# A change to a kernel

A Trainium2 kernel in Tile. Each change is traced through the code before it is run; then its result is given, and at the end why.

## The inputs

From the reference program:

~~~python
D_MODEL = 1024
BATCH = 1
SEQ = 512
DEPTH = 1
DEC_BATCH = 8
DEC_SEQ = 4
PAST_LEN = 4096
PAGE_SIZE = 128
D_CONV = D_MODEL
CONV_K = 31
D_RNN = 5 * D_MODEL // 4
RNN_HEADS = 16
RNN_HEAD_DIM = D_RNN // RNN_HEADS
RNN_CONV_K = 4
RG_C = 8.0
D_FF = 4 * D_MODEL
D_PLE = 256
LN_EPS = 1e-5
DN_ALPHA = (2.0 * DEPTH) ** 0.25
DN_BETA = (8.0 * DEPTH) ** -0.25
OFF_A_VAL = 0
OFF_A_GATE = OFF_A_VAL + D_CONV
OFF_B_X = OFF_A_GATE + D_CONV
OFF_B_GATE = OFF_B_X + D_RNN
OFF_G_A = OFF_B_GATE + D_RNN
OFF_G_B = OFF_G_A + D_MODEL
D_IN = OFF_G_B + D_MODEL
kernel_name = 'conformer_rglru_hybrid_step'
~~~

The reference program's inputs, by name, type and shape:

~~~text
x_prompt: float32 [1, 512, 1024]
x_sample: float32 [8, 4, 1024]
state_conv_a: float32 [1, 8, 30, 1024]
state_conv_b: float32 [1, 8, 3, 1280]
state_h: float32 [1, 8, 1280]
p_prompt: float32 [1, 1, 512, 256]
p_sample: float32 [1, 8, 4, 256]
w_in: float32 [1, 1024, 6656]
w_dw_a: float32 [1, 31, 1024]
b_dw_a: float32 [1, 1024]
ln_a_g: float32 [1, 1024]
ln_a_b: float32 [1, 1024]
w_proj_a: float32 [1, 1024, 1024]
w_dw_b: float32 [1, 4, 1280]
b_dw_b: float32 [1, 1280]
w_rg_a: float32 [1, 16, 80, 80]
b_rg_a: float32 [1, 16, 80]
w_rg_x: float32 [1, 16, 80, 80]
b_rg_x: float32 [1, 16, 80]
rg_lam: float32 [1, 1280]
w_proj_b: float32 [1, 1280, 1024]
w_out: float32 [1, 1024, 1024]
ln1_g: float32 [1, 1024]
ln1_b: float32 [1, 1024]
w_ff1: float32 [1, 1024, 4096]
w_ff2: float32 [1, 4096, 1024]
w_ple_gate: float32 [1, 1024, 1024]
w_ple_proj: float32 [1, 256, 1024]
ln2_g: float32 [1, 1024]
ln2_b: float32 [1, 1024]
~~~

## The kernel

This version passes the check below.

~~~python
from collections import deque
from contextlib import ExitStack
import concourse.bass as bass
import concourse.tile as tile
from concourse import mybir
from concourse.masks import make_identity
from concourse._compat import with_exitstack
F32 = mybir.dt.float32
F32R = mybir.dt.float32r
AF = mybir.ActivationFunctionType
OP = mybir.AluOpType
AX = mybir.AxisListType
P = 128
SEQ, NB, NS = 512, 8, 4
T = SEQ + NB * NS
D, DR, DFF, DPLE = 1024, 1280, 4096, 256
HEADS, HD = 16, 80
CK, RK = 31, 4
EPS = 1e-5
ALPHA = 2.0 ** 0.25
PB = 256
HALVES = ((256, 288), (0, 256))
SLOTS = 71
RAW_BUFS = 3
SPLIT_BUFS = 4
LOAD_AHEAD = 4
HI_AHEAD = 3
LO_AHEAD = 2
LEAD = 1.0
CONV_DUE = 7
CB_DUE = 1
LNA_DUE = 2
RG0_DUE = 8
ROOTS_AFTER = (0, 1)
ORDER = "a0 a1 a2 a3 x0 x1 x2 g0 g1 g2 r0 x3 x4 g3 g4 r1 b0 b1 b2 b3 c0 c1 c2 c3 p0 p1 p2 p3 q0 q1 q2 q3"
_PAR_A = ("b_dw_a", "ln_a_g", "ln_a_b", "ln1_g", "ln1_b")
_PAR_R = ("w_dw_b", "b_dw_b", "b_rg_a", "b_rg_x", "rg_lam", "state_h")
SPAN = (32, 112, 32, 112, 32)
RG_MOVES = (((1, 0, 80, 48),),
            ((0, 0, 0, 32), (2, 0, 112, 16)),
            ((1, 48, 0, 64), (3, 0, 64, 64)),
            ((2, 16, 0, 16), (4, 0, 96, 32)),
            ((3, 64, 0, 48),))
RG_COLS = (0, 896, 1280)
INF = float("inf")
def tname(x):
    return x.tensor.name
def width(ap):
    n = 1
    for d in ap.shape[1:]:
        n *= d
    return n
class Clocks:
    STEP = 0.13
    SETS = {AF.Sigmoid: 1, AF.Exp: 2, AF.Tanh: 2, AF.Sqrt: 3, AF.Gelu_apprx_tanh: 4}
    def __init__(self):
        self.t = dict.fromkeys("TVSGD", 0.0)
        self.ready, self.used, self.rings = {}, {}, {}
        self.set = None
        self.dma = 0.0
        self.end = 0.0
    def ring(self, tag, tile_, bufs):
        r = self.rings.setdefault(tag, [])
        if len(r) >= bufs:
            self.used[tname(tile_)] = self.used.get(r[-bufs], 0.0) + self.STEP
        r.append(tname(tile_))
    def cost(self, e, name, out, args, kw):
        n = width(out)
        if e == "T":
            return 0.23 if name == "transpose" else n / 2400.0
        if e == "V":
            if name == "tensor_reduce":
                n = width(args[0])
            rate = {"reciprocal": 6.4, "tensor_copy": 0.55, "tensor_scalar": 0.5, "memset": 0.02}.get(name, 1.04)
            return (0.02 if name == "memset" else 0.08) + n * rate / 1000.0
        if e == "S":
            t = 0.085 + 0.85 * n / 1000.0 + 0.095 * sum(hasattr(kw.get(k), "tensor") for k in ("bias", "scale"))
            new = self.SETS.get(args[1])
            if new and new != self.set:
                self.set = new
                t += 1.3
            return t
        return 0.11 + n * (2.2 if name in ("tensor_mul", "tensor_add") else 1.0) / 1000.0
    def op(self, e, name, out, args, kw):
        ins = [a for a in list(args) + list(kw.values()) if hasattr(a, "tensor")]
        o = tname(out)
        start = max([self.t[e], self.used.get(o, 0.0) if e != "T" or kw.get("start") or name == "transpose" else 0.0]
                    + [self.ready.get(tname(a), 0.0) for a in ins])
        if e == "D":
            self.t["D"] = start + 0.47
            self.dma = max(self.dma, start + 1.1) + width(out) * out.shape[0] * 4 / 360e3
            end = self.dma + 0.9
        else:
            end = self.t[e] = start + self.cost(e, name, out, args, kw)
        self.ready[o] = end + self.STEP
        for a in ins + [out]:
            self.used[tname(a)] = max(self.used.get(tname(a), 0.0), end)
        self.end = max(self.end, end)
class Engine:
    def __init__(self, clocks, key, eng):
        self.clocks, self.key, self.eng = clocks, key, eng
    def __getattr__(self, name):
        fn = getattr(self.eng, name)
        def call(out, *args, **kw):
            self.clocks.op(self.key, name, out, args, kw)
            return fn(out, *args, **kw)
        return call
@with_exitstack
def tile_hybrid_step(ctx: ExitStack, tc: tile.TileContext, I, O):
    nc = tc.nc
    ctx.enter_context(tc.manual_schedule())
    cpool = ctx.enter_context(tc.tile_pool(name="const", bufs=1))
    apool = ctx.enter_context(tc.tile_pool(name="act", bufs=SLOTS))
    wpool = ctx.enter_context(tc.tile_pool(name="wts", bufs=1))
    ppool = ctx.enter_context(tc.tile_pool(name="psum", bufs=1, space=bass.MemoryType.PSUM))
    def act(name, dt=F32):
        return apool.tile([P, T], dt, tag="act", name=name)
    def mm_psum(name):
        ps = ppool.tile([P, 1024], F32, tag="mm", name=name, bufs=3)
        clocks.ring("mm", ps, 3)
        return ps
    def misc_psum(name):
        ps = ppool.tile([P, 512], F32, tag="misc", name=name, bufs=2)
        clocks.ring("misc", ps, 2)
        return ps
    def tok(ps):
        return ps[:, PB:PB + T]
    def tokh(ps, h):
        o, n = HALVES[h]
        return ps[:, PB + o:PB + o + n]
    def cols(t, h):
        o, n = HALVES[h]
        return t[:, o:o + n]
    clocks = Clocks()
    TE, V, S, G, DMA = (Engine(clocks, k, e) for k, e in
                        zip("TVSGD", (nc.tensor, nc.vector, nc.scalar, nc.gpsimd, nc.sync)))
    ident = cpool.tile([P, P], F32, name="ident")
    make_identity(nc, ident)
    ones = cpool.tile([P, P], F32R, name="ones")
    eps_t = cpool.tile([P, 1], F32, name="eps_t")
    G.memset(eps_t, EPS)
    ones_f = cpool.tile([P, P], F32, name="ones_f")
    G.memset(ones_f, 1.0 / D)
    S.activation(ones, ones_f, AF.Copy)
    specs = []
    def w_spec(w, row0, nk, col0, ncol):
        src = w[row0:row0 + nk * P, col0:col0 + ncol].rearrange("(k p) m -> p k m", p=P)
        def load(raw):
            DMA.dma_start(raw[:, :nk * ncol].rearrange("p (k m) -> p k m", k=nk), src)
        specs.append((load, nk * ncol))
    def rg_spec(g, gate_, part):
        src = I["w_rg"][g, gate_, :, RG_COLS[part]:RG_COLS[part + 1]]
        n = RG_COLS[part + 1] - RG_COLS[part]
        if part:
            stacked.add(len(specs))
        specs.append((lambda raw: DMA.dma_start(raw[:, :n], src), n))
    raws, his, splits, held, fast, stacked = {}, {}, {}, set(), set(), set()
    state = {"next": 0, "loaded": 0, "hi": 0, "lo": 0, "done": 0}
    def load_raw():
        j = state["loaded"]
        raws[j] = wpool.tile([P, 1024], F32, tag="raw", name=f"raw{j}", bufs=RAW_BUFS)
        clocks.ring("raw", raws[j], RAW_BUFS)
        specs[j][0](raws[j])
        state["loaded"] += 1
    def parts(j, tag):
        if j in held:
            return [act(f"{tag}{j}_{i}", F32R)[:, :512] for i in range(2)]
        t = wpool.tile([P, 1024], F32R, tag=tag, name=f"{tag}{j}", bufs=SPLIT_BUFS)
        clocks.ring(tag, t, SPLIT_BUFS)
        return [t[:, :specs[j][1]]]
    def pieces(j, ts):
        w = specs[j][1] // len(ts)
        return [(t, raws[j][:, i * w:i * w + w]) for i, t in enumerate(ts)]
    def split_hi():
        j = state["hi"]
        his[j] = parts(j, "hi")
        for t, raw in pieces(j, his[j]):
            S.activation(t, raw, AF.Copy)
        state["hi"] += 1
    def split_lo():
        j = state["lo"]
        if j in stacked:
            hi = his.pop(j)
            rows = slice(64, 96)
            V.tensor_sub(hi[0][rows], raws[j][rows, :specs[j][1]], hi[0][rows].bitcast(F32))
            raws.pop(j)
            splits[j] = (hi, None)
            state["lo"] += 1
            return
        lo, hi = parts(j, "lo"), his.pop(j)
        for (t, raw), th_ in zip(pieces(j, lo), hi):
            V.tensor_sub(t, raw, th_.bitcast(F32))
        raws.pop(j)
        splits[j] = (hi, lo)
        state["lo"] += 1
    def in_buffers(j):
        return j - sum(1 for k in held if k < j)
    def may_split(j):
        return j in held or in_buffers(j) < in_buffers(state["done"]) + SPLIT_BUFS
    def stream(e, i):
        more = 2 if i in fast else 0
        if e == "D":
            j = state["loaded"]
            if j < len(specs) and j <= i + LOAD_AHEAD + more and j < state["lo"] + RAW_BUFS:
                return 0.0, load_raw
        if e == "S":
            j = state["hi"]
            if j < state["loaded"] and j <= i + HI_AHEAD + more and may_split(j):
                return clocks.ready[tname(raws[j])], split_hi
        if e == "V":
            j = state["lo"]
            if j < state["hi"] and j <= i + LO_AHEAD + more:
                return clocks.ready[tname(his[j][-1])], split_lo
        return None
    def next_chunk():
        i = state["next"]
        need(i)
        while state["lo"] <= i:
            for e in "DSV":
                it = stream(e, i)
                if it:
                    it[1]()
        state["next"] += 1
        fill()
        return splits.pop(i)
    def done(n=1):
        state["done"] += n
        fill()
    beside = []
    count = [0]
    class Seq:
        def __init__(self, prio, steps, due):
            self.prio, self.steps, self.due = prio, deque(steps), INF if due is None else due
            self.ready, self.last = 0.0, count[0]
        def when(self):
            r = self.ready
            for d in self.steps[0][2:]:
                r = max(r, d() if callable(d) else clocks.ready.get(tname(d), INF))
            return r
        def step(self):
            clocks.end = 0.0
            self.steps.popleft()[1]()
            count[0] += 1
            self.ready, self.last = clocks.end + clocks.STEP, count[0]
            if not self.steps:
                beside.remove(self)
    def put(prio, steps, due=None):
        count[0] += 1
        beside.append(Seq(prio, steps, due))
    def need(chunk):
        while True:
            q = [it for it in beside if it.due <= chunk]
            if not q:
                return
            it = min(q, key=lambda s_: (s_.when(), s_.prio, s_.last))
            assert it.when() < INF
            it.step()
    def fill():
        horizon = clocks.t["T"] + LEAD
        moved = True
        while moved:
            moved = False
            for e in "DSVGT":
                while clocks.t[e] < horizon:
                    now = clocks.t[e]
                    it = stream(e, state["next"] - 1)
                    if it and it[0] <= now:
                        it[1]()
                        moved = True
                        continue
                    best = None
                    for sq_ in beside:
                        if sq_.steps[0][0] == e:
                            w = sq_.when()
                            if w <= now:
                                k = (0, sq_.prio, sq_.last)
                            elif w < horizon and e != "T":
                                k = (1, w, sq_.prio)
                            else:
                                continue
                            if best is None or k < best[0]:
                                best = (k, sq_.step)
                    if it and it[0] < horizon and (best is None or (best[0][0] and it[0] <= best[0][1])):
                        best = (None, it[1])
                    if best is None:
                        break
                    best[1]()
                    moved = True
                    if e == "T":
                        break
    def mm(ps, w, c0, a, start, stop, halves=(0, 1), rows=P):
        passes = ((w[0], a[0]), (w[0], a[1]), (w[1], a[0])) if len(a) > 1 else ((w[0], a[0]),)
        for pi, (ww, aa) in enumerate(passes):
            c = c0 % 512 if len(ww) > 1 else c0
            for h in halves:
                TE.matmul(tokh(ps, h), ww[c0 // 512 if len(ww) > 1 else 0][:rows, c:c + P],
                                 cols(aa, h)[:rows], start=start and pi == 0, stop=stop and pi == len(passes) - 1)
    def plan(w, rows, col0, npair):
        for p in range(npair):
            for r in range(0, rows, 4 * P):
                w_spec(w, r, min(4, (rows - r) // P), col0 + 256 * p, 256)
    def pair(acts, mt0, evac, nkt=None):
        nkt = nkt or len(acts)
        pss = [mm_psum(f"ps{state['next']}_{j}") for j in range(2)]
        for k0 in range(0, nkt, 4):
            w = next_chunk()
            nk = min(4, nkt - k0)
            for j in range(2):
                for k in range(nk):
                    mm(pss[j], w, k * 256 + j * P, acts[k0 + k], k0 + k == 0, k0 + k == nkt - 1)
                    fill()
                if k0 + nk == nkt:
                    evac(mt0 + j, pss[j], None)
            state["done"] += 1
    def by_halves(acts, mt0, nmt, evac, between=None):
        nkt = len(acts)
        chunks = []
        nch = nkt // 4
        for h in range(2):
            for j in range(nmt):
                if h == 0 and j % 2 == 0:
                    for _ in range(nch):
                        chunks.append(next_chunk())
                ps = mm_psum(f"psq{state['next']}_{h}_{j}")
                for k in range(nkt):
                    mm(ps, chunks[(j // 2) * nch + k // 4], (k % 4) * 256 + (j % 2) * P, acts[k],
                       k == 0, k == nkt - 1, halves=(h,))
                    fill()
                evac(mt0 + j, ps, h)
                if h == 1 and j % 2:
                    done(nch)
                if between is not None:
                    between(h, j)
    def split_later(prio, src, name, done_, due, *deps):
        hi, lo = [], []
        def first():
            hi.append(act(name + "h", F32R))
            S.activation(hi[0], src, AF.Copy)
        def second():
            lo.append(act(name + "l", F32R))
            V.tensor_sub(lo[0], src, hi[0].bitcast(F32))
            done_((hi[0], lo[0]))
        put(prio, [("S", first) + deps, ("V", second)], due)
    def split_act(src, name, hi_eng=None, lo_eng=None):
        hi, lo = act(name + "h", F32R), act(name + "l", F32R)
        S.activation(hi, src, AF.Copy)
        (lo_eng or V).tensor_sub(lo, src, hi.bitcast(F32))
        return hi, lo
    w_in = I["w_in"][0]
    def plan_a(p):
        plan(w_in, D, 1024 + 256 * p, 1)
        plan(w_in, D, 256 * p, 1)
    def plan_rg(g):
        for gate_ in range(2):
            for part in range(2):
                rg_spec(g, gate_, part)
    PLANS = {"a": plan_a, "x": lambda p: plan(w_in, D, 2048 + 256 * p, 1), "g": lambda p: plan(w_in, D, 3328 + 256 * p, 1),
             "r": plan_rg, "b": lambda p: plan(w_in, D, 5632 + 256 * p, 1),
             "c": lambda p: plan(w_in, D, 4608 + 256 * p, 1),
             "p": lambda p: plan(I["w_proj_b"][0], DR, 256 * p, 1),
             "q": lambda p: plan(I["w_proj_a"][0], D, 256 * p, 1)}
    AT = {}
    for step in ORDER.split():
        AT[step] = len(specs)
        PLANS[step[0]](int(step[1]))
    RG_AT, PROJ_B, PROJ_A = (AT["r0"], AT["r1"]), AT["p0"], AT["q0"]
    OUT_AT = len(specs)
    plan(I["w_out"][0], D, 0, 4)
    held.update(range(OUT_AT + 4, OUT_AT + 10))
    fast.update(range(OUT_AT + 2, OUT_AT + 16))
    for j in range(2):
        w_spec(I["w_ple_proj"][0], 0, 2, 512 * j, 512)
    held.update(range(len(specs) + 4, len(specs) + 8))
    plan(I["w_ple_gate"][0], D, 0, 4)
    ff_order = [(1, 0), (1, 1), (2, 0), (1, 2), (2, 1), (1, 3), (2, 2), (2, 3)]
    for kind, q in ff_order:
        if kind == 1:
            plan(I["w_ff1"][0], D, 1024 * q, 4)
        else:
            for p in range(4):
                for r in range(2):
                    w_spec(I["w_ff2"][0], 1024 * q + 512 * r, 4, 256 * p, 256)
    held.update(range(len(specs) - 4, len(specs)))
    x = []
    x_raw = {}
    def load_x(cts):
        for ct in cts:
            x_raw[ct] = act(f"xr{ct}")
            DMA.dma_start(x_raw[ct], I["x"][P * ct:P * ct + P])
    def split_x(cts):
        for ct in cts:
            x.append(split_act(x_raw.pop(ct), f"x{ct}"))
    load_x([0])
    load_raw()
    load_x(range(1, 4))
    load_raw()
    load_x(range(4, 8))
    load_raw()
    split_hi()
    split_x([0])
    split_lo()
    split_x(range(1, 4))
    split_hi()
    split_lo()
    split_x(range(4, 8))
    names_a = _PAR_A
    NA = CK + len(names_a)
    par_a = cpool.tile([P, NA, 8], F32, name="par_a")
    ctx_a = [apool.tile([P, 2, NB, CK - 1 + NS], F32, tag="act", name=f"ctx_a{j}") for j in range(4)]
    R_OFF = {"w_dw_b": 24, "b_dw_b": 28, "b_rg_a": 29, "b_rg_x": 30, "rg_lam": 31, "state_h": 32}
    NR_ = 40
    par_r = cpool.tile([P, NR_, 10], F32, name="par_r")
    ctx_b = cpool.tile([P, 10, NB, RK - 1 + NS], F32, name="ctx_b")
    c2 = cpool.tile([P, 10], F32, name="c2")
    nc4 = cpool.tile([P, 10], F32, name="nc4")
    hl = cpool.tile([P, 10, 1 + NB], F32, name="hl")
    def A(name, ct):
        j = CK + names_a.index(name)
        return par_a[:, j, ct:ct + 1]
    def R(name, ct, k=0):
        j = R_OFF[name] + k
        return par_r[:, j, ct:ct + 1]
    stage = {}
    def load_params():
        for t, n in ((par_a, "par_a"), (par_r, "par_r")):
            DMA.dma_start(t, I[n])
    def load_states():
        for j in range(4):
            stage[j] = act(f"sst{j}")
            DMA.dma_start(stage[j][:, :2 * NB * (CK - 1)].rearrange("p (c r) -> p c r", c=2),
                              I["state_a"][:, 2 * j:2 * j + 2])
    def place_states():
        G.tensor_copy(ctx_b[:, :, :, 0:RK - 1], par_r[:, 0:24, :].rearrange("p (b r) c -> p c b r", r=RK - 1))
        for j in range(4):
            S.activation(ctx_a[j][:, :, :, 0:CK - 1],
                         stage[j][:, :2 * NB * (CK - 1)].rearrange("p (c b r) -> p c b r", c=2, r=CK - 1), AF.Copy)
    def param_math():
        lam = par_r[:, R_OFF["rg_lam"], :]
        def small(n):
            return cpool.tile([P, 10], F32, name=n)
        nl, al, e, d, z, z2, s = (small(n) for n in ("nl", "al", "e", "d", "z", "z2", "s"))
        V.tensor_scalar(nl, lam, -1.0, None, op0=OP.mult)
        V.tensor_max(al, lam, nl)
        S.activation(e, al, AF.Exp, scale=-1.0)
        V.tensor_scalar(d, e, 2.0, None, op0=OP.add)
        V.reciprocal(d, d)
        V.tensor_mul(z, e, d)
        V.tensor_mul(z2, z, z)
        V.tensor_scalar(s, z2, 1.0 / 19.0, 1.0 / 17.0, op0=OP.mult, op1=OP.add)
        for k in (15, 13, 11, 9, 7, 5, 3, 1):
            V.tensor_mul(s, s, z2)
            V.tensor_scalar(s, s, 1.0 / k, None, op0=OP.add)
        V.tensor_mul(s, s, z)
        V.tensor_scalar(nl, nl, 0.0, None, op0=OP.max)
        V.scalar_tensor_tensor(s, s, 2.0, nl, op0=OP.mult, op1=OP.add)
        V.tensor_scalar(c2, s, 4.0, None, op0=OP.mult)
        V.tensor_scalar(nc4, s, -8.0, None, op0=OP.mult)
    class Norm:
        def __init__(self, name, tiles, total):
            self.n, self.t, self.total = name, tiles, total
            self.mu, self.rs = {}, {}
            self.v = None
            self.s2 = None
            self.sq = {}
        def prep_hi(self, src, h):
            if self.s2 is None:
                self.s2 = (act(self.n + "sh", F32R), act(self.n + "sl", F32R))
            S.activation(cols(self.s2[0], h), cols(src, h), AF.Copy)
        def prep_lo(self, src, h):
            V.tensor_sub(cols(self.s2[1], h), cols(src, h), cols(self.s2[0], h).bitcast(F32))
        def mean_prep(self, h):
            self.prep_hi(self.total, h)
            self.prep_lo(self.total, h)
        def _mm(self, pair_, h, nm):
            ps = misc_psum(self.n + nm + str(h))
            o, n = HALVES[h]
            for i in range(2):
                TE.matmul(ps[:, :n], ones, cols(pair_[i], h), start=i == 0, stop=i == 1)
            return ps[:, :n]
        def mean_mm(self, h):
            self.mu[h] = self._mm(self.s2, h, "mu")
        def center(self, h, ct):
            if self.v is None:
                self.v = act(self.n + "v")
            d = cols(self.t[ct], h)
            V.tensor_sub(d, d, self.mu[h])
            if ct == 0:
                S.activation(cols(self.v, h), d, AF.Square)
            else:
                if (ct, "sq") not in self.sq:
                    self.sq[ct, "sq"] = act(f"{self.n}sq{ct}")
                S.activation(cols(self.sq[ct, "sq"], h), d, AF.Square)
        def add_sq(self, h, ct):
            if ct:
                V.tensor_add(cols(self.v, h), cols(self.v, h), cols(self.sq[ct, "sq"], h))
        def var_prep(self, h):
            self.prep_hi(self.v, h)
            self.prep_lo(self.v, h)
        def var_mm(self, h):
            ps = self._mm(self.s2, h, "va")
            S.activation(cols(self.v, h), ps, AF.Sqrt, bias=eps_t)
            V.reciprocal(cols(self.v, h), cols(self.v, h))
        def norm(self, h, ct, eng=None):
            d = cols(self.t[ct], h)
            (eng or V).tensor_mul(d, d, cols(self.v, h))
    sg, u, ca = [None] * 8, [None] * 8, [None] * 8
    sum_a = [None]
    out_a = {}
    todo = []
    def evac_gate_a(mt, ps, h):
        sg[mt] = act(f"sg{mt}")
        S.activation(sg[mt], tok(ps), AF.Sigmoid)
    def evac_val_a(mt, ps, h):
        u[mt] = act(f"u{mt}")
        V.tensor_mul(u[mt], tok(ps), sg[mt])
        sg[mt] = None
        G.tensor_copy(st_u[:, mt, :], u[mt][:, SEQ - (CK - 1):SEQ])
        G.tensor_copy(ctx_a[mt // 2][:, mt % 2, :, CK - 1:], u[mt][:, SEQ:].rearrange("p (b t) -> p b t", t=NS))
        todo.append(mt)
        if mt > 1:
            while todo:
                queue_conv_a(todo.pop(0))
    def queue_conv_a(ct):
        def wk(k):
            return par_a[:, k, ct:ct + 1]
        prod = {}
        def products():
            for t in range(NS):
                if t % 2 == 0:
                    prod[t // 2] = apool.tile([P, NB, 2, CK], F32, tag="act", name=f"prod{ct}_{t}")
                G.tensor_mul(prod[t // 2][:, :, t % 2, :], ctx_a[ct // 2][:, ct % 2, :, t:t + CK],
                             par_a[:, 0:CK, ct].unsqueeze(1).to_broadcast([P, NB, CK]))
        def reduce(t):
            cv = conv_s[:, ct, :].rearrange("p (b t) -> p b t", t=NS)
            V.tensor_reduce(cv[:, :, 2 * t:2 * t + 2], prod[t], op=OP.add, axis=AX.X)
        def first():
            ca[ct] = act(f"ca{ct}")
            S.activation(ca[ct][:, :SEQ], u[ct][:, :SEQ], AF.Identity, scale=wk(CK - 1), bias=A("b_dw_a", ct))
            S.activation(ca[ct][:, SEQ:], conv_s[:, ct, :], AF.Identity, bias=A("b_dw_a", ct))
        def tap(k):
            s = CK - 1 - k
            V.scalar_tensor_tensor(ca[ct][:, s:SEQ], u[ct][:, :SEQ - s], wk(k), ca[ct][:, s:SEQ],
                                   op0=OP.mult, op1=OP.add)
        def last():
            if sum_a[0] is None:
                sum_a[0] = act("sum_a")
                G.tensor_copy(sum_a[0], ca[ct])
            else:
                G.tensor_add(sum_a[0], sum_a[0], ca[ct])
        turn = lambda: 0.0 if len(summed) >= ct // 2 * 2 - 1 else INF
        steps = [("G", products, turn), ("V", lambda: reduce(0)), ("V", lambda: reduce(1)), ("S", first)]
        steps += [("V", lambda k=k: tap(k)) for k in range(CK - 1)]
        put(3 + 0.1 * (ct // 2), steps + [("G", last)] + [("V", lambda: summed.append(ct))],
            PROJ_A - CONV_DUE)
    summed = []
    conv_s = cpool.tile([P, 8, NB * NS], F32, name="conv_s")
    st_u = cpool.tile([P, 8, CK - 1], F32, name="st_u")
    def store_a():
        DMA.dma_start(O[2], st_u)
        for j in range(4):
            DMA.dma_start(O[5][:, 2 * j:2 * j + 2], ctx_a[j])
    load_params()
    load_raw()
    load_states()
    load_raw()
    def run_a(p):
        pair(x, 2 * p, evac_gate_a)
        pair(x, 2 * p, evac_val_a)
        if p == 0:
            place_states()
            param_math()
            while todo:
                queue_conv_a(todo.pop(0))
        if p == 3:
            put(5, [("D", store_a, st_u, *ctx_a)])
    bx, cb, cbs, gate, hb = [None] * 10, [None] * 10, [None] * 10, [None] * 10, [None] * 10
    def evac_bx(mt, ps, h):
        bx[mt] = act(f"bx{mt}")
        S.activation(bx[mt], tok(ps), AF.Copy)
        G.tensor_copy(ctx_b[:, mt, :, RK - 1:], bx[mt][:, SEQ:].rearrange("p (b t) -> p b t", t=NS))
        G.tensor_copy(tb[:, mt, :], bx[mt][:, SEQ - 3:SEQ])
        conv_b(mt)
        if mt % 2:
            conv_b_sample(mt - 1)
            for ct in (mt - 1, mt):
                put(1 + 0.01 * ct, [("V", lambda k=k, ct=ct: conv_tap_b(ct, k)) for k in range(RK - 1)]
                    + [("S", lambda ct=ct: split_hi_cb(ct), cb[ct]), ("V", lambda ct=ct: split_lo_cb(ct)),
                       ("D", lambda ct=ct: move_rows(ct))], RG_AT[ct // 5] - CB_DUE)
    spans = {}
    def move_rows(ct):
        b0 = ct // 5 * 5
        for m, d, r, n in RG_MOVES[ct - b0]:
            k = b0 + m
            if k not in spans:
                spans[k] = tuple(act(f"span{k}_{i}", F32R) for i in range(1 if SPAN[m] == 32 else 2))
            to = [(0, 0), (1, 0)] if len(spans[k]) > 1 else [(0, 0), (0, 32), (0, 64)]
            for i, (t, o) in enumerate(to):
                DMA.dma_start(spans[k][t][o + d:o + d + n].bitcast(F32), cbs[ct][i % 2][r:r + n].bitcast(F32))
    def split_hi_cb(ct):
        cbs[ct] = (act(f"cb{ct}h", F32R), act(f"cb{ct}l", F32R))
        S.activation(cbs[ct][0], cb[ct], AF.Copy)
    def split_lo_cb(ct):
        V.tensor_sub(cbs[ct][1], cb[ct], cbs[ct][0].bitcast(F32))
    def conv_tap_b(ct, k):
        s = RK - 1 - k
        V.scalar_tensor_tensor(cb[ct][:, s:SEQ], bx[ct][:, :SEQ - s], par_r[:, R_OFF["w_dw_b"] + k, ct:ct + 1], cb[ct][:, s:SEQ],
                               op0=OP.mult, op1=OP.add)
    def conv_b(ct):
        cb[ct] = act(f"cb{ct}")
        S.activation(cb[ct][:, :SEQ], bx[ct][:, :SEQ], AF.Identity, scale=R("w_dw_b", ct, RK - 1),
                     bias=R("b_dw_b", ct))
    def conv_b_sample(c0):
        ws = R_OFF["w_dw_b"]
        acc_, t = (cpool.tile([P, 2, NB, NS], F32, tag=f"cbs{i}", name=f"cbs{i}_{c0}", bufs=1) for i in range(2))
        for k in range(RK):
            w = par_r[:, ws + k, c0:c0 + 2].unsqueeze(2).unsqueeze(3).to_broadcast([P, 2, NB, NS])
            G.tensor_mul(t if k else acc_, ctx_b[:, c0:c0 + 2, :, k:k + NS], w)
            if k:
                G.tensor_add(acc_, acc_, t)
        for j in range(2):
            G.tensor_scalar(cb[c0 + j][:, SEQ:].rearrange("p (b t) -> p b t", t=NS), acc_[:, j], R("b_dw_b", c0 + j),
                            None, op0=OP.add)
    tb = cpool.tile([P, 10, RK - 1], F32, name="tb")
    def store_b():
        DMA.dma_start(O[3], tb)
        DMA.dma_start(O[6], ctx_b)
    def evac_bgate(mt, ps, h):
        gate[mt] = act(f"gate{mt}")
        S.activation(gate[mt], tok(ps), AF.Gelu_apprx_tanh)
    th, sq, aa, gg = ([None] * 10 for _ in range(4))
    def rg_group(g):
        b0 = 5 * g
        def prod(mt, w, isx):
            ps = mm_psum(f"rg{g}_{mt}_{isx}")
            ct = b0 + mt
            mm(ps, w[0], P * mt, cbs[ct], True, False)
            if mt % 2:
                mm(ps, w[0], 640 + P * (mt // 2), spans[ct], False, True, rows=112)
            else:
                mm(ps, w[1], P * (mt // 2), spans[ct], False, True, rows=96)
            if not isx:
                th[ct] = act(f"th{ct}")
                S.activation(th[ct], tok(ps), AF.Sigmoid, bias=R("b_rg_a", ct))
            else:
                gg[ct] = act(f"gg{ct}")
                S.activation(gg[ct], tok(ps), AF.Sigmoid, bias=R("b_rg_x", ct))
                G.tensor_mul(gg[ct], gg[ct], cb[ct])
            fill()
        def decay_act(mt):
            ct = b0 + mt
            aa[ct] = act(f"aa{ct}")
            S.activation(aa[ct], th[ct], AF.Exp, scale=nc4[:, ct:ct + 1])
            S.activation(th[ct], th[ct], AF.Tanh, scale=c2[:, ct:ct + 1])
        def roots(mt):
            ct = b0 + mt
            sq[ct] = act(f"sq{ct}")
            S.activation(sq[ct], th[ct], AF.Sqrt)
        def scan(mt):
            ct = b0 + mt
            t8 = cpool.tile([P, NB], F32, tag="t8", name=f"t8_{ct}", bufs=2)
            a0 = aa[ct][:, SEQ::NS]
            def last():
                V.tensor_tensor_scan(sq[ct], aa[ct], gg[ct], 0.0, op0=OP.mult, op1=OP.add)
                G.tensor_copy(hl[:, ct, :], sq[ct][:, SEQ - 1::NS])
                G.tensor_mul(gate[ct], gate[ct], sq[ct])
            def part(p):
                if p == 0:
                    hb[ct] = (act(f"hb{ct}h", F32R), act(f"hb{ct}l", F32R))
                    S.activation(hb[ct][0], gate[ct], AF.Copy)
                else:
                    V.tensor_sub(hb[ct][1], gate[ct], hb[ct][0].bitcast(F32))
            fns = [
                lambda: V.scalar_tensor_tensor(aa[ct], aa[ct], 1.0, th[ct], op0=OP.add, op1=OP.mult),
                lambda: V.scalar_tensor_tensor(sq[ct], aa[ct], -2.0, sq[ct], op0=OP.add, op1=OP.mult),
                lambda: V.memset(sq[ct][:, 0:1], -1.0),
                lambda: V.tensor_scalar(aa[ct], aa[ct], -1.0, 1.0, op0=OP.mult, op1=OP.add),
                lambda: V.scalar_tensor_tensor(gg[ct], gg[ct], -1.0, sq[ct], op0=OP.mult, op1=OP.mult),
                lambda: V.tensor_mul(t8, a0, par_r[:, R_OFF["state_h"]:R_OFF["state_h"] + NB, ct]),
                lambda: V.tensor_add(gg[ct][:, SEQ::NS], gg[ct][:, SEQ::NS], t8),
                lambda: V.memset(a0, 0.0),
                last]
            due = PROJ_B + ct // 4 if g else RG_AT[1] + RG0_DUE
            put((2 if g else 0.9) + 0.01 * ct, [("V", f, aa[ct], sq[ct], gg[ct]) for f in fns]
                + [("S", lambda: part(0)), ("V", lambda: part(1))], due)
        for isx in (1, 0):
            w = [next_chunk(), next_chunk()]
            for mt in range(5):
                prod(mt, w, isx)
                if mt > 2:
                    done()
        def all_decays():
            for mt in range(5):
                decay_act(mt)
        def all_roots():
            for mt in range(5):
                roots(mt)
            for mt in range(5):
                scan(mt)
        put(1.9 if g else 0.8, [("S", all_decays, th[b0 + 4]), ("S", all_roots, lambda: 0.0)],
            PROJ_B - 1 if g else RG_AT[1] + RG0_DUE)
    def run_x(p):
        pair(x, 2 * p, evac_bx)
        if p == 4:
            put(5, [("D", store_b, tb, ctx_b)])
    lna = Norm("lna", ca, None)
    cas = [None] * 8
    def lna_out(ct):
        y, s = [], []
        def act_part():
            y.append(act(f"lay{ct}"))
            s.append(act(f"las{ct}"))
            S.activation(y[0], ca[ct], AF.Identity, scale=A("ln_a_g", ct), bias=A("ln_a_b", ct))
            S.activation(s[0], y[0], AF.Sigmoid)
            G.tensor_mul(y[0], y[0], s[0])
        def part(p):
            if p == 0:
                cas[ct] = (act(f"cas{ct}h", F32R), act(f"cas{ct}l", F32R))
                S.activation(cas[ct][0], y[0], AF.Copy)
            else:
                V.tensor_sub(cas[ct][1], y[0], cas[ct][0].bitcast(F32))
        put(0.3 + 0.01 * ct, [("V", lambda: V.tensor_mul(ca[ct], ca[ct], lna.v)), ("S", act_part),
                              ("S", lambda: part(0)), ("V", lambda: part(1))], PROJ_A + ct // 4)
    def lna_steps():
        def start():
            lna.total = sum_a[0]
        def prep(f, h):
            return [("S", lambda: lna.prep_hi(f(), h)), ("V", lambda: lna.prep_lo(f(), h))]
        steps = [("V", start, lambda: 0.0 if len(summed) == 8 else INF)]
        for h in range(2):
            steps += prep(lambda: lna.total, h)
        steps += [("T", lambda: lna.mean_mm(0)), ("T", lambda: lna.mean_mm(1))]
        seq_ = [(h, ct) for ct in range(8) for h in range(2)]
        for i, (h, ct) in enumerate(seq_):
            steps.append(("V", lambda h=h, ct=ct: lna.center(h, ct)))
            if i > 1:
                steps.append(("V", lambda i=i: lna.add_sq(*seq_[i - 2])))
        steps += [("V", lambda: lna.add_sq(0, 7)), ("V", lambda: lna.add_sq(1, 7))]
        for h in range(2):
            steps += prep(lambda: lna.v, h)
        steps += [("T", lambda: lna.var_mm(0)), ("T", lambda: lna.var_mm(1))]
        put(0.2, steps + [("V", lambda: [lna_out(ct) for ct in range(8)])], PROJ_A - LNA_DUE)
    lna_steps()
    sb = [None] * 8
    def evac_gb(mt, ps, h):
        sb[mt] = act(f"sb{mt}")
        S.activation(sb[mt], tok(ps), AF.Sigmoid)
    def evac_projb(mt, ps, h):
        V.tensor_mul(sb[mt], tok(ps), sb[mt])
    def run_p(p):
        pair(hb, 2 * p, evac_projb, nkt=10)
        if p == 3:
            DMA.dma_start(O[4], hl)
    sa = [None] * 8
    def evac_ga(mt, ps, h):
        sa[mt] = act(f"sa{mt}")
        S.activation(sa[mt], tok(ps), AF.Sigmoid)
    mix = [None] * 8
    p_raw = []
    def load_rest():
        load_x(range(8))
        for t in range(2):
            p_raw.append(act(f"pr{t}"))
            DMA.dma_start(p_raw[t], I["p"][P * t:P * t + P])
    def evac_proja(mt, ps, h):
        V.tensor_mul(sa[mt], tok(ps), sa[mt])
        (G if mt < 6 else V).tensor_add(sa[mt], sa[mt], sb[mt])
        def keep(parts_):
            mix[mt] = parts_
        split_later(0.4 + 0.01 * mt, sa[mt], f"mix{mt}", keep, OUT_AT + mt // 4, sa[mt])
    def run_q(p):
        pair(cas, 2 * p, evac_proja, nkt=8)
        if p == 0:
            load_rest()
    runs = {"a": run_a, "x": run_x, "g": lambda p: pair(x, 2 * p, evac_bgate), "r": rg_group,
            "b": lambda p: pair(x, 2 * p, evac_gb), "c": lambda p: pair(x, 2 * p, evac_ga), "p": run_p,
            "q": run_q}
    for step in ORDER.split():
        runs[step[0]](int(step[1]))
    hb = cas = ca = None
    res = [None] * 8
    sum1 = act("sum1")
    def evac_out(mt, ps, h):
        if res[mt] is None:
            res[mt] = act(f"res{mt}")
        r, st = cols(res[mt], h), cols(sum1, h)
        V.scalar_tensor_tensor(r, cols(x_raw[mt], h), ALPHA, tokh(ps, h), op0=OP.mult, op1=OP.add)
        if mt == 0:
            G.tensor_copy(st, r)
        else:
            V.tensor_add(st, st, r)
    pin = []
    ln1 = Norm("ln1", res, sum1)
    x1 = [(act(f"x1h{c}", F32R), act(f"x1l{c}", F32R)) for c in range(8)]
    def center(n, h, cts):
        for ct in cts:
            n.center(h, ct)
            if ct:
                n.add_sq(h, ct - 1)
        if cts[-1] == 7:
            n.add_sq(h, 7)
    def finish1(h, cts, lo_cts):
        for ct in cts:
            ln1.norm(h, ct)
            r = cols(res[ct], h)
            S.activation(r, r, AF.Identity, scale=A("ln1_g", ct), bias=A("ln1_b", ct))
            S.activation(cols(x1[ct][0], h), r, AF.Copy)
        for ct in lo_cts:
            V.tensor_sub(cols(x1[ct][1], h), cols(res[ct], h), cols(x1[ct][0], h).bitcast(F32))
    def between1(h, j):
        if h == 0 and j in (3, 5):
            t = j // 2 - 1
            pin.append(split_act(p_raw[t], f"p{t}"))
        if h == 0 and j == 7:
            ln1.mean_prep(0)
        if h == 1:
            if j == 0:
                ln1.mean_mm(0)
            if j < 2:
                center(ln1, 0, ((0, 1, 2, 3), (4, 5, 6, 7))[j])
            if j == 1:
                ln1.var_prep(0)
            if j == 3:
                ln1.var_mm(0)
            if j > 2:
                finish1(0, range(2 * j - 6, min(8, 2 * j - 4)), range(max(0, 2 * j - 8), 2 * j - 6))
            if j == 7:
                ln1.mean_prep(1)
    by_halves(mix, 0, 8, evac_out, between1)
    pp = [None] * 8
    for j in range(2):
        w = next_chunk()
        for c in range(4):
            ps = mm_psum(f"pps{j}_{c}")
            for k in range(2):
                mm(ps, w, k * 512 + c * P, pin[k], k == 0, k == 1)
            i = 4 * j + c
            pp[i] = act(f"pp{i}")
            S.activation(pp[i], tok(ps), AF.Copy)
            if i == 1:
                ln1.mean_mm(1)
            if 1 <= i < 5:
                center(ln1, 1, (2 * i - 2, 2 * i - 1))
            if i == 4:
                ln1.var_prep(1)
            if i == 6:
                ln1.var_mm(1)
        done()
    acc = [act(f"acc{c}") for c in range(8)]
    def evac_ple(mt, ps, h):
        a = cols(acc[mt], h)
        S.activation(a, tokh(ps, h), AF.Sigmoid)
        V.tensor_mul(a, a, cols(pp[mt], h))
        V.scalar_tensor_tensor(a, cols(res[mt], h), ALPHA, a, op0=OP.mult, op1=OP.add)
    def between2(h, j):
        if h == 0 and j < 5:
            finish1(1, range(2 * j, min(8, 2 * j + 2)), range(max(0, 2 * j - 2), 2 * j))
    by_halves(x1, 0, 8, evac_ple, between2)
    res = pp = None
    hid = {}
    def evac_ff1(q):
        hid[q] = [None] * 8
        def f(mt, ps, h):
            t = act(f"ff{q}_{mt}")
            S.activation(t, tok(ps), AF.Relu)
            S.activation(t, t, AF.Square)
            hid[q][mt] = split_act(t, f"hid{q}_{mt}")
        return f
    def evac_ff2(mt, ps, h):
        a = acc[mt] if h is None else cols(acc[mt], h)
        V.tensor_add(a, a, tok(ps) if h is None else tokh(ps, h))
    yp = O[0]
    ys = O[1]
    rows = {}
    stats = {}
    def turn(ps, t, cts, c0):
        nr = P if t < 4 else 32
        for ct in cts:
            TE.transpose(ps[:nr, c0 + P * (ct % 4):c0 + P * (ct % 4) + P],
                                acc[ct][:, P * t:P * t + nr], ident)
        return ps[:nr, c0:c0 + 512]
    def span(ps, t, a, b):
        return ps[:P if t < 4 else 32, a:b]
    def row_stats(t, j, ps):
        nr = P if t < 4 else 32
        if t not in stats:
            stats[t] = (cpool.tile([P, 3, 6], F32, tag="bn", name=f"bn{t}", bufs=3),
                        cpool.tile([P, 2], F32, tag="mv", name=f"mv{t}", bufs=3))
        V.bn_stats(stats[t][0][:nr, j, :], ps)
    def row_scale(t, n):
        nr = P if t < 4 else 32
        bn, mv = stats[t]
        V.bn_aggr(mv[:nr], bn[:nr, 0:n])
        S.activation(mv[:nr, 1:2], mv[:nr, 1:2], AF.Sqrt, bias=eps_t[:nr])
        V.reciprocal(mv[:nr, 1:2], mv[:nr, 1:2])
    def row_out(t, j, ps, beside_vector=False):
        nr = P if t < 4 else 32
        mean, scale = stats[t][1][:nr, 0:1], stats[t][1][:nr, 1:2]
        c = slice(512 * j, 512 * j + 512)
        g, b = rows["g"][:nr, c], rows["b"][:nr, c]
        y = act(f"y{t}_{j}")[:nr, :512]
        if beside_vector:
            shift = cpool.tile([P, 1], F32, name=f"shift{t}")
            V.scalar_tensor_tensor(shift[:nr], mean, -1.0, scale, op0=OP.mult, op1=OP.mult)
            S.activation(y, ps, AF.Identity, scale=scale, bias=shift[:nr])
            G.tensor_mul(y, y, g)
            G.tensor_add(y, y, b)
        else:
            V.scalar_tensor_tensor(y, ps, mean, g, op0=OP.subtract, op1=OP.mult)
            V.scalar_tensor_tensor(y, y, scale, b, op0=OP.mult, op1=OP.add)
        DMA.dma_start((yp[P * t:P * t + P] if t < 4 else ys)[:, c], y)
    def tile_out(t):
        ps = mm_psum(f"yo{t}")
        parts = [turn(ps, t, range(4 * j, 4 * j + 4), 512 * j) for j in range(2)]
        for j in range(2):
            row_stats(t, j, parts[j])
        row_scale(t, 2)
        for j in range(2):
            row_out(t, j, parts[j])
    early = {}
    def between3(h, j):
        if h == 1 and j == 0:
            for nm in ("g", "b"):
                rows[nm] = wpool.tile([P, D], F32, tag="raw", name=f"rows_{nm}", bufs=RAW_BUFS)
                DMA.dma_start(rows[nm], I["ln2_" + nm].to_broadcast([P, D]))
        if h == 1 and j in (1, 3, 5):
            tile_out((4, 2, 3)[j // 2])
        if h == 1 and j == 4:
            for t in (0, 1):
                early[t] = turn(misc_psum(f"ye{t}"), t, range(4), 0)
                row_stats(t, 0, early[t])
    for kind, q in ff_order:
        if kind == 1:
            e = evac_ff1(q)
            for p in range(4):
                pair(x1, 2 * p, e)
        elif q < 3:
            for p in range(4):
                pair(hid[q], 2 * p, evac_ff2)
            hid[q] = None
        else:
            by_halves(hid[q], 0, 8, evac_ff2, between3)
    ps = mm_psum("yo01")
    for cts in (range(4, 7), range(7, 8)):
        for t in (0, 1):
            turn(ps, t, cts, 512 * t)
            row_stats(t, cts[0] // 3, span(ps, t, 512 * t + P * (cts[0] - 4), 512 * t + P * (cts[-1] - 3)))
    for t in (0, 1):
        row_scale(t, 3)
    row_out(0, 0, early[0], True)
    row_out(0, 1, span(ps, 0, 0, 512))
    row_out(1, 0, early[1])
    row_out(1, 1, span(ps, 1, 512, 1024))
_WEIGHTS = ("w_in", "w_proj_a", "w_proj_b", "w_out", "w_ff1", "w_ff2", "w_ple_gate",
            "w_ple_proj")
_OUTS = [(SEQ, D), (NB * NS, D), (P, 8, CK - 1), (P, 10, RK - 1), (P, 10, 1 + NB),
         (P, 8, NB, CK - 1 + NS), (P, 10, NB, RK - 1 + NS)]
def layout(inputs):
    import numpy as np
    n = {k: np.asarray(v) for k, v in inputs.items()}
    def per_channel(names, d):
        rows = np.concatenate([n[k].reshape(-1, d) for k in names])
        return rows.reshape(-1, d // P, P).transpose(2, 0, 1)
    out = {k: n[k] for k in _WEIGHTS}
    out["x"] = np.concatenate([n["x_prompt"].reshape(SEQ, D), n["x_sample"].reshape(-1, D)]).T
    out["p"] = np.concatenate([n["p_prompt"].reshape(SEQ, DPLE), n["p_sample"].reshape(-1, DPLE)]).T
    out["par_a"] = per_channel(("w_dw_a",) + _PAR_A, D)
    out["par_r"] = per_channel(("state_conv_b",) + _PAR_R, DR)
    out["state_a"] = n["state_conv_a"].reshape(NB * (CK - 1), 8, P).transpose(2, 1, 0)
    rg = out["w_rg"] = np.zeros((2, 2, P, RG_COLS[-1]), np.float32)
    for i, k in enumerate(("w_rg_x", "w_rg_a")):
        for g in range(2):
            w = np.zeros((640, 640), np.float32)
            for h in range(8):
                w[h * HD:h * HD + HD, h * HD:h * HD + HD] = n[k].reshape(HEADS, HD, HD)[g * 8 + h]
            for t in range(5):
                rg[g, i, :, P * t:P * t + P] = w[P * t:P * t + P, P * t:P * t + P]
                for m, d, r, rows in RG_MOVES[t]:
                    c = (640 if m % 2 else RG_COLS[1]) + P * (m // 2)
                    for o in (0,) if m % 2 else (0, 32, 64):
                        rg[g, i, o + d:o + d + rows, c:c + P] = w[P * t + r:P * t + r + rows, P * m:P * m + P]
    out["ln2_g"], out["ln2_b"] = n["ln2_g"], n["ln2_b"]
    return {k: np.ascontiguousarray(v) for k, v in out.items()}
def unlay(o):
    import numpy as np
    def rows(a, d):
        return np.ascontiguousarray(a.reshape(P, d // P, -1).transpose(2, 1, 0).reshape(-1, d))
    y, ys, ap, bp, h, as_, bs = o
    return (y.reshape(1, SEQ, D), ys.reshape(NB, NS, D), rows(ap, D)[None, None], rows(bp, DR)[None, None],
            rows(h[:, :, 0:1], DR)[None],
            rows(as_[..., NS:], D).reshape(1, NB, CK - 1, D), rows(bs[..., NS:], DR).reshape(1, NB, RK - 1, DR),
            rows(h[:, :, 1:], DR)[None])
def kernel(**inputs):
    import numpy as _np
    import concourse.bacc as _bacc
    from concourse.bass_utils import run_bass_kernel_spmd as _run
    nc = _bacc.Bacc("TRN2", target_bir_lowering=False, num_devices=1)
    arrays, ins = {}, {}
    for name, a in layout(inputs).items():
        arrays[f"in_{name}_dram"] = a
        ins[name] = nc.dram_tensor(f"in_{name}_dram", a.shape, F32, kind="ExternalInput").ap()
    outs = [nc.dram_tensor(f"out_{i}_dram", s, F32, kind="ExternalOutput").ap() for i, s in enumerate(_OUTS)]
    with tile.TileContext(nc) as tc:
        tile_hybrid_step(tc, ins, outs)
    r = _run(nc, [arrays], core_ids=[0])
    return unlay([_np.asarray(r.results[0][f"out_{i}_dram"]) for i in range(len(_OUTS))])
~~~

## The check

Each version is built for the chip and then run in the instruction-level simulator with its race detector on. The run must end, and the outputs must be finite and agree with the reference within bounds. A version can fail by a data race, a semaphore race, a deadlock, NaN or inf, wrong values, a read of memory that it has not written, or a refusal by the build. The simulator fills memory that was never written with NaN and refuses most reads of bytes that still belong to an earlier tile. Tile gives a tile its slot at its first write; tiles of one tag take their slots in the order in which the code first writes them, while other ready work may be reordered; a deadlock over slots is found when the kernel is built. The race detector takes semaphore waits and drains, with what follows from them, as order. Queue order serves between TensorE's matmuls and transposes, except in the row-tile case below; on another engine it does not order a compute instruction's write after an earlier compute instruction's read, whatever the distance. It also counts as data races, when nothing orders them, two engines on one PSUM bank and 32-partition quadrant, reads included; two matmuls from different row tiles of one tiling mode into one bank and quadrant; and two Pool instructions in which different Q7 cores both read or both write the same 16 partitions, the cores being counted from each operand's start partition. A wait on an engine's compute instruction covers its earlier compute instructions. Most reads of SBUF or PSUM bytes last written under another tensor's name are refused, padding included.

## Change 1, to the kernel above

~~~diff
--- before.py
+++ after.py
@@ -31,6 +31,7 @@
 CB_DUE = 1
 LNA_DUE = 2
 RG0_DUE = 8
+RG_PRIO = (1.5, 2.0)
 ROOTS_AFTER = (0, 1)
 ORDER = "a0 a1 a2 a3 x0 x1 x2 g0 g1 g2 r0 x3 x4 g3 g4 r1 b0 b1 b2 b3 c0 c1 c2 c3 p0 p1 p2 p3 q0 q1 q2 q3"
 _PAR_A = ("b_dw_a", "ln_a_g", "ln_a_b", "ln1_g", "ln1_b")
@@ -653,7 +654,7 @@
             S.activation(th[ct], th[ct], AF.Tanh, scale=c2[:, ct:ct + 1])
         def roots(mt):
             ct = b0 + mt
-            sq[ct] = act(f"sq{ct}")
+            sq[ct] = th[ct]
             S.activation(sq[ct], th[ct], AF.Sqrt)
         def scan(mt):
             ct = b0 + mt
@@ -670,7 +671,6 @@
                 else:
                     V.tensor_sub(hb[ct][1], gate[ct], hb[ct][0].bitcast(F32))
             fns = [
-                lambda: V.scalar_tensor_tensor(aa[ct], aa[ct], 1.0, th[ct], op0=OP.add, op1=OP.mult),
                 lambda: V.scalar_tensor_tensor(sq[ct], aa[ct], -2.0, sq[ct], op0=OP.add, op1=OP.mult),
                 lambda: V.memset(sq[ct][:, 0:1], -1.0),
                 lambda: V.tensor_scalar(aa[ct], aa[ct], -1.0, 1.0, op0=OP.mult, op1=OP.add),
@@ -680,7 +680,7 @@
                 lambda: V.memset(a0, 0.0),
                 last]
             due = PROJ_B + ct // 4 if g else RG_AT[1] + RG0_DUE
-            put((2 if g else 0.9) + 0.01 * ct, [("V", f, aa[ct], sq[ct], gg[ct]) for f in fns]
+            put(RG_PRIO[g] + 0.01 * ct, [("V", f, aa[ct], sq[ct], gg[ct]) for f in fns]
                 + [("S", lambda: part(0)), ("V", lambda: part(1))], due)
         for isx in (1, 0):
             w = [next_chunk(), next_chunk()]
@@ -696,7 +696,16 @@
                 roots(mt)
             for mt in range(5):
                 scan(mt)
-        put(1.9 if g else 0.8, [("S", all_decays, th[b0 + 4]), ("S", all_roots, lambda: 0.0)],
+        firsts = []
+        def first(mt):
+            ct = b0 + mt
+            V.scalar_tensor_tensor(aa[ct], aa[ct], 1.0, th[ct], op0=OP.add, op1=OP.mult)
+            firsts.append(clocks.end)
+        def all_firsts():
+            for mt in range(5):
+                put(RG_PRIO[g], [("V", lambda mt=mt: first(mt))], PROJ_B - 1 if g else RG_AT[1] + RG0_DUE)
+        put(RG_PRIO[g] - 0.1, [("S", all_decays, th[b0 + 4]), ("V", all_firsts),
+                               ("S", all_roots, lambda: firsts[-1] + 0.13 if len(firsts) == 5 else INF)],
             PROJ_B - 1 if g else RG_AT[1] + RG0_DUE)
     def run_x(p):
         pair(x, 2 * p, evac_bx)
~~~

### Trace

1. The diff, hunk by hunk.
- Hunk 1 adds `RG_PRIO = (1.5, 2.0)`, a priority pair for the build-time list `beside`.
- Hunk 2: `sq[ct] = th[ct]`, so the Sqrt runs in place on `th{ct}`. There are ten fewer tiles of tag `act`.
- Hunk 3 removes the VectorE step `aa = (aa + 1) * th` from `fns` in `scan`.
- Hunk 4: scan priority for g=0 goes from 0.9 to 1.5; for g=1 it stays 2.
- Hunk 5 re-creates the removed step as five one-step sequences through `first` and `all_firsts`. `all_roots` gets the guard `len(firsts) == 5`. The group sequence's priority goes from 0.8 to 1.4 for g=0 and stays 1.9 for g=1. No PSUM tile or shape changes.

2. Values: is the tanh value in `th` consumed before the Sqrt overwrites it? `decay_act` writes `aa = Exp(nc4 * th)`, then `th = Tanh(c2 * th)`. `first(mt)` computes `aa = (aa + 1) * th`, the same operation as the removed lambda. `roots` writes `th = Sqrt(th)`.
After that, `fns` read only `sq`, `aa`, `gg`, `gate`, `t8` and `par_r`: `sq = (aa - 2) * sq`, the memset of column 0, `aa = 1 - aa`, `gg = -gg * sq`, and the scan into `sq[ct]`. None of them needs the tanh value. The arithmetic is unchanged, provided each `first(mt)` is issued before `roots(mt)`.

3. Issue order of `first` against `roots`. The guard is `firsts[-1] + 0.13 if len(firsts) == 5 else INF`. `firsts` is local to each `rg_group` call and is appended after the VectorE instruction is issued.
In `fill`, `w = INF` fails both `w <= now` and `w < horizon`, so the step is skipped. `all_roots` therefore follows all five `first` calls: mt=0 (ct 0 or 5), mt=2, and mt=4 (ct 4 or 9) alike. `clocks.end` is finite there, since `step` sets it to 0 and `op` raises it.

4. Can `assert it.when() < INF` in `need` trip? The five sequences carry the same `due` as the parent: `PROJ_B - 1` for g=1 and `RG_AT[1] + RG0_DUE` for g=0. When the parent is due, so are they.
`need` rebuilds `q` on every pass and picks the minimum `when()`. A `first` sequence has no dependencies and `ready` 0.0, so it is chosen ahead of the parent at INF. After five passes the parent is finite.
`all_firsts` appends to `beside` inside `step`. In `fill`, `best[1]()` runs after the `for sq_ in beside` loop ends, so the list is not mutated under iteration. `all_firsts` comes after `all_decays` in the same deque, so `aa[ct]` exists when `first` runs.

5. Chunk numbers. Each a-step takes 4 chunks, each x, g, b or c step 2, each r step 4, each p step 3, each q step 2.
a0..a3 take 0-15, x0..x2 16-21, g0..g2 22-27, r0 28-31, x3 and x4 32-35, g3 and g4 36-39, r1 40-43, b 44-51, c 52-59. `PROJ_B` = 60 and `PROJ_A` = 72.
For g=0 the group and its scans are due at 48. For g=1 the group is due at 59 and its scans at 61, 61, 61, 62, 62 for ct 5..9.
`pair(hb, ...)` at chunk 60 needs `hb[0..3]`, done by 48. Chunk 61 needs `hb[4..7]`, and `need(61)` forces ct 5..7. Chunk 62 needs `hb[8..9]`. `need(48)` loops until no due sequence is left, so the scans put by `all_roots` are drained in the same call. These due values match the ones that held before the change.

6. The new cross-engine hazard. VectorE `first` reads `th[ct]` and ScalarE Sqrt then writes it, which is a write after a read. ScalarE Tanh writes `th` and `aa` is written by Exp before `first` reads them, which are reads after writes.
All accesses go through the pool tile `th{ct}` under one name, and Tile derives its waits from each tile's access history in program order. Step 3 fixes that order, so the Sqrt waits on the VectorE read.
`sq[ct]` is the same tile object, so later VectorE writes and the Pool reads `G.tensor_copy(hl[:, ct, :], sq[ct][:, SEQ - 1::NS])` are tracked under `th{ct}`. All 544 columns were written under that name by the Sigmoid from `tok(ps)`.

7. Legality of operands. `S.activation(sq[ct], th[ct], AF.Sqrt)` has identical fp32 SBUF input and output patterns, a full overlap with no shift. Both SBUF inputs of `first` start at partition 0. The Trainium skill's "VectorE: DVE Perf Modes" ties its hang to two SBUF inputs starting in different quadrants, which does not arise here. The scan's output `sq[ct]` is distinct from its inputs `aa` and `gg`.

8. Slots of tag `act`, `SLOTS = 71`. Per ct the group previously held `th`, `aa`, `sq` and `gg`, with `th` dying at the first scan step and `sq` at `last`. Now `th` lives until `last` and `sq` has no tile of its own.
Before the change, all five `sq` were written in `all_roots` while all five `th` were live, 20 tiles. Now the peak is 15. Pool bytes are unchanged because `bufs` is fixed.

9. Does the lower g=0 priority raise the peak? At 1.4 to 1.54 the g=0 work ranks behind the `cb` sequences (`1 + 0.01 * ct`, ct 6..9, due at 39) and still ahead of the `conv_a` taps (3.0 to 3.3). The `cb` sequences turn `bx` into two `cbs` tiles plus `spans` earlier, while `aa`, `gg`, `th` and `gate` of ct 0..4 are replaced by `hb` pairs later.
A rough bound at chunk 39: `x` 16, `u` and `ca` up to 16, `sum_a` 1, group 0 up to 20, `gate` 5..9 5, `cb` 5, `cbs` 10, `spans` 7, `ctx_a` 4. That worst case of 84 exceeds 71, but it assumes that no scan of group 0 finishes over eight chunks.
Eight chunks are 8 × 4 × 2 × 3 × 544 / 2400 ≈ 43 µs of modelled TensorE time. Group 0 needs roughly 5 × 4 µs of VectorE and ranks above the taps, so most of it clears before r1. The exact live count depends on the simulated `Clocks` schedule and cannot be formed by hand. Against any delay stands a saving of five tiles at the group's peak.

10. Other places. `t8` has `bufs=2` and five scans. Among ready sequences `fill` takes the lowest priority, and 1.50..1.54 keep the 0.01 spacing, so a scan's `tensor_mul` and `tensor_add` on `t8` stay close in issue order. `need` sorts by `when()` first, but most scan steps have run before chunk 48 by the estimate in step 9.
`gate[ct]` for ct 0..4 is written at g0..g2, before r0, so `last` finds it. PSUM use in `prod` and the weight stream are untouched.

11. Weighing. The values are the same as before (step 2), the issue order is guarded (step 3), and the build-time assert cannot trip (step 4). The riskiest new access is the in-place Sqrt overwriting `th[ct]` that `first` reads; the guard `len(firsts) == 5` closes it, with Tile's wait following from that order. The residual risk is a slot deadlock at build from the shifted priorities (steps 9 and 10), which is possible but not shown and is offset by five fewer live tiles. The forecast is a pass.

Verdict before the run: it passes the check (chance of passing: 83 in 100).

### Result

The version deadlocked.

~~~text
DeadlockException: Deadlock detected!
Tile cb9h_2791 (needed by I-2793, InstActivation from kernel.py::107) is waiting for a slot of tag 'act' of pool 'act' (bufs=71); all of that tag's slots are held by aa0_2301, aa1_2304, aa2_2307, aa3_2310, aa4_2313, ca0_616, ca1_631, ca2_1306, ca3_1358, ca4_2484, ca5_2493, cb5_1700, cb5h_1826, cb5l_1827, cb6_2398, cb6h_2562, cb6l_2563, cb7_2434, cb7h_2670, cb7l_2671, cb8_2546, cb8h_2739, cb8l_2740, cb9_2602, ctx_a3_146, gate0_1804, gate1_1837, gate2_1947, gate3_1978, gate4_2076, gate5_2106, gate6_2700, gate7_2743, gg0_2121, gg1_2141, gg2_2156, gg3_2173, gg4_2189, span5_0_2579, span6_0_1877, sp [cut]
If the tiles on a line above must be live at the same time, raise bufs= for their tag or give some of them another tag.
  line 1011, in kernel: with tile.TileContext(nc) as tc:
~~~

## Trying a fix

Step 9 met this fault and dismissed it: cb9h_2791, needed by I-2793, finds all 71 `act` slots held, among them aa0..aa4, gg0..gg4 and gate0..gate4. The 1.5 in `RG_PRIO` set it off. Group 0 must again outrank the `cb` sequences' `1 + 0.01 * ct`.

~~~diff
--- before.py
+++ after.py
@@ -32,5 +32,5 @@
 LNA_DUE = 2
 RG0_DUE = 8
-RG_PRIO = (1.5, 2.0)
+RG_PRIO = (0.9, 2.0)
 ROOTS_AFTER = (0, 1)
 ORDER = "a0 a1 a2 a3 x0 x1 x2 g0 g1 g2 r0 x3 x4 g3 g4 r1 b0 b1 b2 b3 c0 c1 c2 c3 p0 p1 p2 p3 q0 q1 q2 q3"
~~~

At 0.8 for the group and 0.9 to 0.94 for its scans, ready group 0 work precedes the cb5..cb9 sequences, as before the change, so `aa`, `gg` and `gate` should drain before cb9h asks for a slot. In-place roots still save five tiles. The Sqrt now waits for five VectorE steps, which delays the scans somewhat and shifts the modelled order; another slot shortage, in group 0 or group 1, remains possible but less likely than a pass. Chance of passing: 80 in 100.

The patched version passed the check.

The run confirms that rank decided it: 0.9 for 1.5 cures the fault with the new Sqrt order kept, and adds no wait. It gives up the lower group 0 priorities of hunks 4 and 5; the patched version was not run on a chip. The forecast's "cb5..cb9 sequences" is too wide: cb5h_1826 and cb5l_1827 precede aa0_2301, so cb6..cb9 remained. "Still save five tiles" holds only until the first scan step.

## Why change 1 failed

The rule, from the check and the message: a build deadlocks when a first write needs a slot of a full tag and no holder can be released first. In the original kernel, 0.8 for the group and 0.9 for its scans protected these lines: ready group 0 steps went before the `cb` sequences, and each finished scan turns four tiles into two.

On a chip. The build stops while the instructions are being ordered, so no program exists and nothing reaches a chip.

The trace in hindsight. Step 9 found the place, bounded it at 84 against 71, and dismissed it: "ranks above the taps, so most of it clears before r1". It had just noted that group 0 now ranks behind the `cb` sequences, yet it compared only about 20 µs of scan work with 43 µs. It left out `split_lo` (about 9 µs), four `cb` sequences (about 10 µs), and the new chain of decays, `first` and roots. The patched version keeps that chain and passes.

The five tiles that steps 9 and 11 set against the delay were a transient saving. In the old code `th` died at the first scan step, leaving four tiles per ct, the same as now.

At `need(39)` only `gate5`..`gate7` exist of the five gates that step 9 counts, and the message shows one `ctx_a`, not four. The corrected bound, 79, still exceeded 71. The message also shows cb8h_2739 before gate7_2743, so `fill` was issuing `cb` steps ahead of their due at 39.

The `t8` concern of step 10 was not this fault; the patched version has the same two buffers and passes.

To carry over. When a change lowers the priority of the work that frees slots of a fixed-size tag, or adds a dependency ahead of it, count the live tiles, with that work undone, at the first writes that may now be issued ahead of it, up to the next forced `due` point. Credit a removed tile only if it was still live at that point.
